# A change to a kernel

A Trainium2 kernel in Tile. Each change is traced through the code before it is run; then its result is given, and at the end why.

## The inputs

From the reference program:

~~~python
D_MODEL = 1024
BATCH = 1
SEQ = 256
DEPTH = 1
N_NSA_HEADS = 8
N_KV_HEADS = 2
GQA_GROUP = N_NSA_HEADS // N_KV_HEADS
HEAD_DIM = 64
NSA_WIDTH = N_NSA_HEADS * HEAD_DIM
KV_WIDTH = N_KV_HEADS * HEAD_DIM
N_BRANCHES = 3
N_GATES = N_BRANCHES * N_NSA_HEADS
CMP_BLOCK = 32
CMP_STRIDE = 16
CMP_HIDDEN = 4 * HEAD_DIM
SLC_BLOCK = 64
SLC_TOPK = 16
N_LOCAL_BLOCKS = 2
WINDOW = 512
Q_BLOCK = 128
GMLP_WIDTH = D_MODEL - NSA_WIDTH
N_GMLP_GROUPS = 8
GMLP_GROUP_DIM = GMLP_WIDTH // N_GMLP_GROUPS
GMLP_CHUNK = 128
IN_WIDTH = NSA_WIDTH + 6 * KV_WIDTH + N_GATES + 2 * GMLP_WIDTH
D_FF = ((8 * D_MODEL + 3 * 256 - 1) // (3 * 256)) * 256
N_BUCKETS = 32
REL_MAX_DISTANCE = 128
RMS_EPS = 1e-6
LN_EPS = 1e-5
gather_blocks = jax.vmap(jax.vmap(lambda blocks, ix: blocks[ix]))
CHUNK = 64
EPS = 1e-6
ATTN_HEADS = 16
Q_RANK = 256
KV_RANK = 128
IDX_HEADS = 16
IDX_DIM = 64
TOPK_MAX = 256
NUM_BUCKETS = 32
MAX_DISTANCE = 128
D_INNER = 2 * D_MODEL
SSD_HEADDIM = 64
SSD_GROUPS = 8
def setup_inputs(seed=0):
    out = dict(first_inputs(seed))
    for name, value in second_inputs(seed + 1).items():
        if name != "x":
            out[name + "_2"] = value
    return out
def setup_inputs(seed=0):
    import zlib
    import numpy as np
    out = dict(_drawn_inputs(seed))
    spreads = {}
    factors = {'cmp_pos_k': 8.0,
     'gmlp_ln_b': 6.46,
     'ada_b_2': 2.821,
     'pre_norm_mix_2': 3.737,
     'post_norm_mix_2': 6.491,
     'pre_norm_ffn_2': 4.632,
     'post_norm_ffn_2': 6.746,
     'q_norm_2': 8.0,
     'kv_norm_2': 8.0,
     'rel_bias_2': 7.071,
     'kidx_norm_2': 8.0,
     'conv_b_2': 8.0,
     'd_skip_2': 200.0,
     'ssd_norm_2': 6.615}
    for name, (base, spread) in spreads.items():
        noise = np.random.default_rng([zlib.crc32(name.encode()), seed]).standard_normal(out[name].shape)
        drawn = base * np.exp(spread * noise) if base else spread * noise
        out[name] = jnp.asarray(drawn.astype(out[name].dtype))
    for name, factor in factors.items():
        out[name] = (out[name] * factor).astype(out[name].dtype)
    return out
~~~

## The kernel

This version passes the check below. Parts that the changes do not touch are left out, as marked.

~~~python
import math
from contextlib import ExitStack, contextmanager
import numpy as np
import concourse.bass as bass
import concourse.tile as tile
from concourse import mybir
from concourse.masks import make_identity
F32 = mybir.dt.float32
F32R = mybir.dt.float32r
BF = mybir.dt.bfloat16
I32 = mybir.dt.int32
AF = mybir.ActivationFunctionType
OP = mybir.AluOpType
AX = mybir.AxisListType
PSUM = bass.MemoryType.PSUM
DRAM = bass.MemoryType.DRAM
P = 128
S = 256
D = 1024
DFF = 2816
BIG = 1e30
START1 = [0, 1, 2, 3, 4, 5, 6, 7, 8, 9, 10, 11, 12, 13, 14, 15, 16, 19, 21, 24, 27, 31, 35, 40, 46, 52,
          59, 67, 77, 87, 99, 113]
START2 = [0, 1, 2, 3, 4, 5, 6, 7, 8, 12, 16, 23, 32, 46, 64, 91]
QUEUED = (mybir.EngineType.Activation, mybir.EngineType.DVE, mybir.EngineType.SP)
GELU_A = math.sqrt(0.044715)
GELU_B = math.sqrt(2.0 / math.pi)
CH = 1024
# ... lines 29 to 42 stand in the diff
    for m in range(383):
        n = m - 127
        if n < 0:
            hot[32, m] = BIG
        else:
            hot[np.searchsorted(START1, n, side="right") - 1, m] = -1.0
    hot[32, 383] = BIG
    tri = np.zeros((P, 2 * S + 3 * P + 8 + 2 + 8 + 32), np.float32)
    p = np.arange(P)[:, None]
    l = np.arange(S)[None, :]
    tri[:, 0:S] = p <= l
# ... lines 54 to 78 left out
def body(tc, I, O):
    nc = tc.nc
    v, s, g, pe, sy = nc.vector, nc.scalar, nc.gpsimd, nc.tensor, nc.sync
    ctx = ExitStack()
    cnt = [0]
    def nm(x):
        cnt[0] += 1
        return f"{x}_{cnt[0]}"
    def pool(name, bufs=1, space=None, side=None):
        kw = {"reuse_waits": "tile"}
        if space is not None:
            kw["space"] = space
            if space is DRAM:
                kw = {"space": space}
        if side:
            kw["side"] = side
        return tc.tile_pool(name=name, bufs=bufs, **kw)
    cst = ctx.enter_context(pool("cst"))
    per = ctx.enter_context(pool("per"))
    wp = ctx.enter_context(pool("wp"))
    ps = ctx.enter_context(pool("ps", space=PSUM))
    dr = ctx.enter_context(pool("dr", space=DRAM))
    def T(pl, shape, dt=F32, tag=None, bufs=1):
        n = nm(tag or "t")
        return pl.tile(list(shape), dt, name=n, tag=tag or n, bufs=bufs)
    def ma():
        return T(ps, [P, 512], tag="ma", bufs=2)
    def mb():
        return T(ps, [P, 512], tag="mb", bufs=2)
# ... lines 108 to 112 left out
        return T(ps, [P, 512], tag="tr", bufs=2)
    def atb():
        return T(ps, [P, 512], tag="at", bufs=2)
    def scr(n=1024):
        return T(per, [P, 1024], tag="scr", bufs=NSCR)[:, :n]
    def small(w=1, tag="sm", bufs=12):
        return T(per, [P, 2], tag=tag, bufs=bufs)[:, :w]
    def run(gen):
        for _ in gen:
            pass
    def weave(*parts):
        live = [[gen, float(w), 0.0] for gen, w in parts]
        while live:
            e = min(live, key=lambda x: x[2])
            try:
                next(e[0])
                e[2] += 1.0 / e[1]
            except StopIteration:
                live.remove(e)
    def seq(*gens):
        for gn in gens:
            yield from gn
# ... lines 135 to 141 left out
    def queued(engines=QUEUED, marks=None):
        with ExitStack() as st:
            for ins in mark(engines) if marks is None else marks:
                st.enter_context(tc.issue_after(ins))
            yield
    def once(f, *a):
        f(*a)
        yield
    x = T(per, [P, 2, D])
    g8 = T(per, [P, 8])
    s.dma_start(g8, I["norm_mix_pre"].rearrange("o (a p) -> p (o a)", p=P))
    for c in range(2):
        sy.dma_start(x[:, 0, c * 512:(c + 1) * 512], I["x"][0, 0:P, c * 512:(c + 1) * 512])
    def row(src, n, pl=None, tag="row", bufs=2, off=0, eng=None):
        t = T(pl, [P, n], tag=tag, bufs=bufs) if pl else T(per, [P, 1024], tag=tag, bufs=bufs)[:, :n]
        (eng or s).dma_start(t, bass.AP(tensor=src.tensor, offset=src.offset + off, ap=[[0, P], [1, n]]))
# ... lines 158 to 165 left out
    bdmask, bkt, cmask = tri[:, o:o + 8], tri[:, o + 8:o + 10], tri[:, o + 10:o + 18]
# ... lines 167 to 173 left out
    def powm(m):
        r = small(m.shape[-1])
        g.tensor_tensor(r, m, mhalf[:, :m.shape[-1]], op=OP.pow)
        return r
    def rstd_of(ss, n, eps):
        m = small(ss.shape[-1])
        v.tensor_scalar(m, ss, 1.0 / n, eps, op0=OP.mult, op1=OP.add)
        return powm(m)
    def sumsq(src):
        ss = small()
        s.activation(T(per, [P, 512], BF, tag="junk", bufs=1)[:, :src.shape[-1]], src, AF.Square, accum_out=ss)
# ... lines 185 to 189 left out
    def split_ps(pst, dh, dl, scale=None):
        if scale is None:
            return (s.copy(dh, pst), v.tensor_tensor(dl, pst, dh.bitcast(F32), op=OP.subtract))
        else:
            s.mul(dh, pst, scale)
            v.scalar_tensor_tensor(dl, pst, scale, dh.bitcast(F32), op0=OP.mult, op1=OP.subtract)
    def transpose_split(src, t, dh, dl, k0, scale=None):
        n = src.shape[-1] // P
        for a in range(0, n, 4):
            m = min(4, n - a)
            b = trb()
            for i in range(m):
                pe.transpose(b[:, i * P:(i + 1) * P], src[:, (a + i) * P:(a + i + 1) * P], ident)
# ... lines 203 to 205 left out
    def pair(pl, kt, tag):
        return T(pl, [P, kt, S], F32R, tag=tag + "h"), T(pl, [P, kt, S], F32R, tag=tag + "l")
    def wload(src3, shape, extra=(), tag="raw", bufs=None, pl=None):
        raw = T(pl or wp, [P, CH], tag=tag, bufs=bufs or NRAW)[:, :int(np.prod(shape))]
        raw = raw.rearrange("p (a n) -> p a n", a=shape[0])
        if src3 is not None:
            sy.dma_start(raw, src3)
        for d0, d1, src in extra:
            sy.dma_start(raw[:, :, d0:d1], src)
        return raw
    def wsplit(raw, shape):
        n = int(np.prod(shape))
        hi = T(wp, [P, CH], F32R, tag="hi", bufs=NHI)[:, :n].rearrange("p (a n) -> p a n", a=shape[0])
        lo = T(wp, [P, CH], F32R, tag="lo", bufs=NHI)[:, :n].rearrange("p (a n) -> p a n", a=shape[0])
        s.copy(hi, raw)
        v.tensor_tensor(lo, raw, hi.bitcast(F32), op=OP.subtract)
        return hi, lo
    def ktile(W, k0, kn, c0, n):
        return W[k0 * P:(k0 + kn) * P, c0:c0 + n].rearrange("(a p) n -> p a n", p=P)
# ... lines 225 to 228 left out
    def groups(n, sizes):
        out, i = [], 0
        while i < n:
            k = sizes[min(len(out), len(sizes) - 1)]
# ... lines 233 to 235 left out
    def proj(W, c0, n, KT, xT, evac, extra=None, sizes=(2,), bank=ma, pre=None):
        pc = max(1, CH // n)
        while KT % pc:
            pc -= 1
        xh, xl = xT
        accs = [bank()[:, :n], bank()[:, :n]]
        nch = KT // pc
        for grp in groups(nch, sizes):
            ws = {}
            for ci in grp:
                if pre and ci in pre:
                    raw = pre[ci]
                elif extra is None:
                    raw = wload(ktile(W, ci * pc, pc, c0, n), (pc, n))
                else:
                    raw = wload(None, (pc, n), [(d0, d0 + m, ktile(W, ci * pc, pc, cc, m)) for d0, cc, m in extra])
                ws[ci] = wsplit(raw, (pc, n))
            for t in range(2):
                sl = slice(t * P, (t + 1) * P)
                for ci in grp:
                    hi, lo = ws[ci]
                    for k in range(pc):
                        kk = ci * pc + k
                        mm3(accs[t], xh[:, kk, sl], xl[:, kk, sl], hi[:, k], lo[:, k], kk == 0, kk == KT - 1)
                if grp[-1] == nch - 1:
                    evac(t, accs[t])
                yield
    def proj2(W, KT, xT, evac, order=None, sizes=(2,), tail=4):
        ks = order or list(range(KT))
        get = xT if callable(xT) else (lambda k: (xT[0][:, k], xT[1][:, k]))
        accs = [[ma(), ma()], [mb(), mb()]]
        grps = groups(KT - tail, sizes) + [list(range(KT - tail, KT))]
        for grp in grps:
            ws = {ci: wsplit(wload(ktile(W, ks[ci], 1, 0, 1024), (1, 1024)), (1, 1024)) for ci in grp}
            for t in range(2):
# ... lines 271 to 279 left out
                yield
    def projT(W, c0, n, KT, xT, evac, bank=None, wide=True):
        xh, xl = xT
        cols = min(n, max(2 * P if wide else P, CH // KT))
        pc = min(KT, CH // cols)
        b = None
        for f in range(n // P):
            if f * P % cols == 0:
                ws = [wsplit(wload(ktile(W, k0, pc, c0 + f * P, cols), (pc, cols)), (pc, cols))
                      for k0 in range(0, KT, pc)]
# ... lines 290 to 293 left out
            for k in range(KT):
                hi, lo = ws[k // pc]
                pe.matmul(out, hi[:, k % pc, fs], xh[:, k], start=k == 0, stop=False)
                pe.matmul(out, hi[:, k % pc, fs], xl[:, k], start=False, stop=False)
                pe.matmul(out, lo[:, k % pc, fs], xh[:, k], start=False, stop=k == KT - 1)
            if f % 2 == 1:
                evac(f - 1, b)
                yield
    def residual(t, accs, prow32, grow, shift, xT, want_r):
        ss = [sumsq(a) for a in accs]
        halves = [slice(c * 512, (c + 1) * 512) for c in range(2)]
        xgs = [scr() for _ in range(2)]
        v.tensor_tensor(xgs[0][:, :512], accs[0], prow32[:, halves[0]], op=OP.mult)
        r = rstd2(ss[0], ss[1], D, 1e-6)
        v.tensor_tensor(xgs[1][:, :512], accs[1], prow32[:, halves[1]], op=OP.mult)
        s2 = []
        for c, cs in enumerate(halves):
            v.scalar_tensor_tensor(x[:, t, cs], xgs[c][:, :512], r, x[:, t, cs], op0=OP.mult, op1=OP.add)
            if xT is not None:
                s2.append(sumsq(x[:, t, cs]))
        if xT is None:
            return None
        for c, cs in enumerate(halves):
            xgs[c] = xgs[c][:, 512:]
            if c == 1:
                r2 = rstd2(s2[0], s2[1], D, 1e-6)
            v.tensor_tensor(xgs[c], x[:, t, cs], grow[:, cs], op=OP.mult)
            if want_r:
                transpose_split(xgs[c], t, *xT, 4 * c)
        r32 = T(per, [P, 1], tag="r32", bufs=4)
        v.tensor_scalar(r32, r2, 32.0, None, op0=OP.mult)
        if not want_r:
            for c in range(2):
                cs = slice(c * 512, (c + 1) * 512)
                v.scalar_tensor_tensor(xgs[c], xgs[c], r32, shift[:, cs], op0=OP.mult, op1=OP.add)
                transpose_split(xgs[c], t, *xT, 4 * c)
        return r32
    def row32(src, off=0):
        t = row(src, D, off=off)
        v.tensor_scalar(t, t, 32.0, None, op0=OP.mult)
        return t
    def ffn(xT, w_up, w_down, rs, evac):
        with pool("ffn") as fp:
            hT = pair(fp, 22, "hT")
            pt = {}
            for t in range(2):
                if rs:
                    pt[t] = (T(per, [P, 1], tag="rfa", bufs=2), T(per, [P, 1], tag="rfb", bufs=2))
# ... lines 342 to 347 left out
            def finish(c0, n):
                def f(t, a):
                    if rs and c0 == 0:
                        prep(t)
                    a0, a1 = pt[t] if rs else (0.5, 0.5)
# ... lines 353 to 356 left out
                    v.scalar_tensor_tensor(w, w, a1, a, op0=OP.mult, op1=OP.mult)
# ... lines 358 to 361 left out
            def finishT(f0):
                def f(_, b):
# ... lines 364 to 396 left out
            yield from proj(w_up, 0, 512, 8, xT, keep, sizes=(4,))
            yield from proj(w_up, DFF, 512, 8, xT, finish(0, 512), sizes=(4,), bank=mb)
            nt = NT1 if rs else NT2
            for c0 in range(4, nt, 4):
                n = min(4, 22 - c0) * P
                yield from proj(w_up, c0 * P, n, 8, xT, keep)
                yield from proj(w_up, DFF + c0 * P, n, 8, xT, finish(c0, n), bank=mb)
            for f0 in range(nt, 22, 2):
                yield from projT(w_up, f0 * P, 2 * P, 8, xT, keepT, ma)
                yield from projT(w_up, DFF + f0 * P, 2 * P, 8, xT, finishT(f0), mb)
            yield from proj2(w_down, 22, hT, evac)
    def gelu2(out, a, sq_scale, th_scale):
        t = scr()
        s1, s2 = t[:, :512], t[:, 512:]
        s.activation(s1, a, AF.Square, scale=sq_scale)
        v.scalar_tensor_tensor(s2, s1, 1.0, a, op0=OP.add, op1=OP.mult)
        s.activation(s1, s2, AF.Tanh, scale=th_scale)
        v.scalar_tensor_tensor(out, s1, 1.0, a, op0=OP.add, op1=OP.mult)
    c8 = T(cst, [P, 8])
    th8 = T(cst, [P, 8])
    def conditioning():
        s.dma_start(tri, I["c_tri"])
        s.dma_start(c8, I["c_2"].rearrange("o (a p) -> p (o a)", p=P))
        s.activation(th8, c8, AF.Tanh, scale=0.5)
# ... lines 421 to 430 stand in the diff
            else:
                v.scalar_tensor_tensor(acc, raw, cc, acc, op0=OP.mult, op1=OP.add)
            if k < 7:
                yield
        def quarters(src, off=0):
            t = scr(256)
            s.dma_start(t, bass.AP(tensor=src.tensor, offset=src.offset + off, ap=[[256, 4], [0, 32], [1, 256]]))
            return t
        m = quarters(I["ada_b_2"], j * D)
        gain = {1: "pre_norm_mix_2", 2: "post_norm_mix_2", 4: "pre_norm_ffn_2", 5: "post_norm_ffn_2"}.get(j)
        b = atb()[:, :256]
        for c in range(4):
            pe.matmul(b[c * 32:(c + 1) * 32], ones[:, 0:32], acc[:, c * 256:(c + 1) * 256], start=True, stop=True)
        v.tensor_tensor(m, b, m, op=OP.add)
        if gain:
            gr = quarters(I[gain])
            v.scalar_tensor_tensor(m, m, 1.0 if j in (1, 4) else 0.0, gr, op0=OP.add, op1=OP.mult)
            if j in (2, 5):
                v.tensor_scalar(m, m, 32.0, None, op0=OP.mult)
        s.dma_start(mods[j:j + 1, :].rearrange("o (c n) -> (o c) n", c=4), m[0:P:32])
        yield
    def mod_row(j, pl=None, tag="row", bufs=2):
        return row(mods[j, :], D, pl, tag, bufs)
    W = I["w_in"][0]
    first = {ci: wload(ktile(W, 2 * ci, 2, 512, 512), (2, 512)) for ci in range(2)}
    sy.dma_start(x[:, 1], I["x"][0, P:S, :])
    xT = pair(per, 8, "xT")
    r1 = {}
    def first_x(t):
        for a in (0, 4):
            b = trb()
            for i in range(4):
                pe.transpose(b[:, i * P:(i + 1) * P], x[:, t, (a + i) * P:(a + i + 1) * P], ident)
            xg = scr(512).rearrange("p (a n) -> p a n", a=4)
            v.tensor_tensor(xg, b.rearrange("p (a n) -> p a n", a=4),
                            g8[:, a:a + 4, None].to_broadcast([P, 4, P]), op=OP.mult)
            after = split_ps(xg, *(z[:, a:a + 4, t * P:(t + 1) * P] for z in xT))
        return after
    def first_rstd(t):
        r = rstd2(sumsq(x[:, t, :512]), sumsq(x[:, t, 512:]), D, 1e-6)
        rr = T(per, [P, 8], tag="r1", bufs=2)
        for i, f in enumerate((1.0, -0.125, 0.5, GELU_A, GELU_B)):
# ... lines 473 to 478 stand in the diff
        qT = T(ap, [P, 4, S])
        kT = T(ap, [P, 4, 2, S])
        gate = T(ap, [P, 2, 24])
        kds = {}
        def ev_q(t, a):
            q_sb = scr(512)
            s.activation(q_sb, a, AF.Copy, scale=r1[t][:, 1:2])
            b = trb()
            for i in range(4):
                pe.transpose(b[:, i * P:(i + 1) * P], q_sb[:, i * P:(i + 1) * P], ident)
            v.tensor_copy(qT[:, :, t * P:(t + 1) * P], b.rearrange("p (a n) -> p a n", a=4))
# ... lines 490 to 493 left out
        def tr_k(t, js):
# ... lines 495 to 499 left out
            for i, j in enumerate(js):
                s.copy(kT[:, j, :, t * P:(t + 1) * P],
# ... lines 502 to 518 left out
        def compress(j, pos, w1, w2):
            p16 = T(aw, [16, P], tag="p16", bufs=1)
            s.dma_start(p16, pos.rearrange("(a b) d -> a (b d)", b=2))
# ... lines 522 to 527 left out
            for par in range(2):
                hp = slice(par * 64, par * 64 + 64)
                for gg in range(2):
                    src = kT[hp, j, gg, :].rearrange("p (b k r) -> p r k b", r=2, k=8)
                    for hf in range(2):
                        v.tensor_tensor(X[hp, hf * 8:hf * 8 + 8, gg, 0:15],
                                        src[:, par, :, hf:hf + 15],
                                        posT[hp, hf * 8:hf * 8 + 8, None].to_broadcast([64, 8, 15]), op=OP.add)
            yield
            acc = atb()[:, :256]
            w1r = w1.rearrange("(a p) n -> p a n", p=P)
            for hf in range(4):
                raw = wload(w1r[:, hf * 4:hf * 4 + 4, :], (4, 256), tag="cw", bufs=3, pl=aw)
                for a in range(4):
                    pe.matmul(acc[a * 32:(a + 1) * 32], X[:, hf * 4 + a].rearrange("p g b -> p (g b)"), raw[:, a],
                              start=hf == 0, stop=hf == 3)
                if hf % 2:
                    yield
            parts = scr(256)
            v.tensor_copy(parts, acc)
            pre = atb()[:, :64]
# ... lines 549 to 581 left out
            yield
# ... lines 583 to 585 left out
        def bias_tables():
# ... lines 587 to 592 left out
            b = atb()
            pe.matmul(b[:8, :384], tab, hot, start=True, stop=True)
            v.tensor_copy(fx, b[:8, :384])
            scratch = T(dr, [8, 384])
            s.dma_start(scratch, fx)
            sc = scratch[:, :]
            s.dma_start(B1, bass.AP(tensor=sc.tensor, offset=sc.offset, ap=[[1, P], [384, 8], [1, S]]))
# ... lines 600 to 602 left out
        def attention():
            PTc = T(aw, [P, S], tag="PTc", bufs=1)
            for t in range(2):
                sl = slice(t * P, (t + 1) * P)
                lg = atb()[:, :P]
# ... lines 608 to 615 left out
                v.tensor_tensor(L, L, m8[:, :, None].to_broadcast([P, 8, 16]), op=OP.subtract)
# ... lines 617 to 626 left out
                yield
            spans = ((slice(0, P), P), (slice(P, P + S), S))
            for pr in range(4):
                PT = {}
                for h in (2 * pr, 2 * pr + 1):
# ... lines 632 to 636 left out
                    for br in range(2):
                        lg = atb()
# ... lines 639 to 650 left out
                    for br in range(2):
# ... lines 652 to 657 left out
                        s.copy(PT[h, br], b[:, :P + S])
                    yield
                oT = mb()[:, :S]
                pe.matmul(oT, VBD[:, 2 * pr:2 * pr + 2].rearrange("p h d -> p (h d)"), PTc, start=True, stop=False)
                for br in range(2):
                    for k in range(2):
                        for h in (2 * pr, 2 * pr + 1):
# ... lines 665 to 670 left out
                split_ps(oT, mT[0][:, pr], mT[1][:, pr])
                yield
# ... lines 673 to 692 left out
        def ev_v(t, a):
            if not lnr:
                lnr["g"] = row(I["gmlp_ln_g"], D // 2)
                lnr["b"] = row(I["gmlp_ln_b"], D // 2)
# ... lines 697 to 708 left out
            v.tensor_scalar(z, z, ag[:, 0:1], r_, op0=OP.subtract, op1=OP.mult)
# ... lines 710 to 713 left out
        def gm_fin(t):
            z, gm = zs[t][:, :512], zs[t][:, 512:].rearrange("p (h d) -> p h d", h=8)
            sv = atb()
# ... lines 717 to 723 left out
            yield
        kv = proj(W, 512, 512, 8, xT, ev_kv, pre=first)
        first_x(0)
        with queued():
            next(kv)
        with queued():
            first_x(1)
        with queued():
            next(kv)
            run(kv)
            bias_tables()
# ... lines 735 to 740 stand in the diff
            run(proj(W, 1024, 280, 8, xT, ev_w))
        wa, wf = SCHED["a1"]
        with queued(marks=marks):
            weave((seq(ck, cv, attention()), wa),
                  (seq(once(gmlp_weights), proj(W, 1304, 512, 8, xT, ev_u), proj(W, 1816, 512, 8, xT, ev_v),
                       gm_fin(0), gm_fin(1)), wf))
        prow = row32(I["norm_mix_post"])
        grow = row(I["norm_ffn_pre"], D)
        xT = pair(per, 8, "xT")
        rf = {}
        def ev_o(t, accs):
            rf[t] = residual(t, accs, prow, grow, None, xT, True)
# ... lines 753 to 837 stand in the diff
    mixp = T(bp, [P, 2, 1024])
    dtv = T(bp, [P, 2, 32])
    yz = [T(bp, [P, 2, S], tag="yz", bufs=5) for _ in range(4)]
    cw = T(bp, [P, P + 48])
    W = I["w_in_2"]
    def ev_z(i0):
        def f(f0, b):
            for i in range(2):
                ft = i0 + f0 + i
                src = b[:, i * S:(i + 1) * S]
                h = scr(S)
                s.activation(h, src, AF.Tanh, scale=0.5)
                v.scalar_tensor_tensor(yz[ft // 2][:, ft % 2], h, 1.0, src, op0=OP.add, op1=OP.mult)
        return f
    def ev_th(dst, c):
        def f(t, a):
            s.activation(dst[t][:, c:c + 512], a, AF.Tanh, scale=0.5)
        return f
    def zproj(f0, n):
        return projT(W, 464 + f0 * P, n * P, 8, xT, ev_z(f0), ma if f0 < NZ else None, wide=False)
    def conv_prep(pl):
        cv = T(pl, [P, S], tag="cva", bufs=2)
# ... lines 860 to 867 left out
    def conv(f, pst, out, pl):
        a = T(pl, [P, S], tag="cva", bufs=3 if pl is sps[0] else 2)
# ... lines 870 to 874 left out
        h = scr(S) if pl is not sps[0] else T(pl, [P, S], tag="cvh", bufs=2)
# ... lines 876 to 879 left out
    def ssd_in(g2, pl):
        if g2 % 4 == 0:
            bc, xs = (T(bp, [P, 4, S], tag="b0", bufs=2) for _ in range(2))
        else:
            bc, xs = (T(sps[0], [P, 4, S], tag=n) for n in ("bc", "xs"))
        st[g2] = (bc, xs)
        def ev_conv(dst, f0c, d0):
            def f(f0, b):
                for i in range(2):
                    conv(f0c + f0 + i, b[:, i * S:(i + 1) * S], dst[:, d0 + f0 + i], pl)
            return f
        bank = None if pl is sps[0] else ma
        for j in range(2):
            yield from projT(W, 4560 + 1024 * j + g2 * P, 256, 8, xT, ev_conv(bc, 16 + 8 * j + g2, 2 * j), bank, wide=False)
        yield from projT(W, 2512 + 2 * g2 * P, 512, 8, xT, ev_conv(xs, 2 * g2, 0), bank, wide=False)
        z0 = max(NZ, 2 * g2)
        if z0 < 2 * g2 + 4:
            yield from zproj(z0, 2 * g2 + 4 - z0)
    latg = pool("lat")
    ap = latg.__enter__()
    qnT = pair(ap, 2, "qn")
    kvT = T(ap, [P, S])
    kiT = [T(ap, [P, S], F32R) for _ in range(2)]
# ... lines 903 to 906 left out
    def ev_lat(t, a):
# ... lines 908 to 922 left out
        s.copy(kvT[:, sl], b[:, 256:384])
        split_ps(b[:, 384:512], kiT[0][:, sl], kiT[1][:, sl])
    def indexer():
        qi = pair(ap, 8, "mT")
        def ev_qi(f0, b):
            for i in range(2):
                h, l = slice(i * 64, i * 64 + 64), slice(64 - i * 64, 128 - i * 64)
                src = b[h].rearrange("p (a n) -> p a n", a=2)
                hi = qi[i][h, f0:f0 + 2]
                s.copy(hi, src)
                v.tensor_tensor(qi[i][l, f0:f0 + 2], src, hi.bitcast(F32), op=OP.subtract)
        yield from projT(I["w_qidx_2"], 0, 1024, 2, qnT, ev_qi, mb)
        for t in range(2):
            sl = slice(t * P, (t + 1) * P)
            acc = T(ap, [P, S], tag="acc", bufs=2)
            for h in (0, 1, 4, 5, 8, 9, 12, 13):
                b = atb()
                for i in range(2):
                    for j in range(2):
                        pe.matmul(b[:, i * S:(i + 1) * S], qi[h % 2][:, h // 2 + i, sl], kiT[j], start=j == 0,
                                  stop=j == 1)
                r = T(ap, [P, 4, S], tag="bq", bufs=3)[:, 0:2].rearrange("p a n -> p (a n)")
                s.activation(r, b, AF.Relu)
                for i in range(2):
                    w = wix[:, t, h + 2 * i:h + 2 * i + 1]
                    if h + i == 0:
                        v.tensor_scalar(acc, r[:, :S], w, None, op0=OP.mult)
                    else:
                        v.scalar_tensor_tensor(acc, r[:, i * S:(i + 1) * S], w, acc, op0=OP.mult, op1=OP.add)
                yield
            de = scr(512)
            d, e = de[:, :S], de[:, S:]
            v.tensor_scalar(d, pmat[:, 0], pcol[:, 0, t:t + 1], 64.0, op0=OP.subtract, op1=OP.mult)
            v.scalar_tensor_tensor(d, pmat[:, 2], pcol[:, 2, t:t + 1], d, op0=OP.subtract, op1=OP.add)
            v.tensor_scalar(e, d, 0.0, -3e38, op0=OP.is_gt, op1=OP.mult)
            v.tensor_tensor(acc, acc, e, op=OP.add)
            for i in range(8):
                m8 = T(ap, [P, 8], tag="m8", bufs=2)
                v.max(m8, acc)
                v.match_replace(acc, m8, acc, -3.4e38)
                if i % 2:
                    yield
            v.tensor_scalar(acc, acc, -3.39e38, BIG, op0=OP.is_gt, op1=OP.mult)
            v.tensor_scalar(d, d, 0.0, BIG, op0=OP.is_gt, op1=OP.mult)
            msk[t] = T(ap, [P, S], tag="msk", bufs=2)
            v.tensor_tensor(msk[t], acc, d, op=OP.max)
    msk = {}
    def latent_v():
        raw = wload(I["w_uv_2"].rearrange("h c d -> c h d"), (16, 64))
        for t in range(2):
            for c in range(2):
                b = mb()
                pe.matmul(b, kvT[:, t * P:(t + 1) * P], raw[:, c * 8:(c + 1) * 8].rearrange("p h d -> p (h d)"),
                          start=True, stop=True)
                s.copy(kvu[:, t, c * 512:(c + 1) * 512], b)
        yield
    mTp = []
    def heads():
        mT = pair(ap, 8, "mT")
        mTp.append(mT)
        for h4 in range(0, 16, 4):
            bias = [T(ap, [P, 4, S], tag="bq", bufs=3) for _ in range(2)]
            for t in range(2):
                sy.dma_start(bias[t], bias_dr[t, :, h4:h4 + 4, :])
                v.tensor_tensor(bias[t], bias[t], msk[t][:, None, :].to_broadcast([P, 4, S]), op=OP.add)
            qT = {}
            def ev_uq(f0, b):
                qT[f0] = T(ap, [P, 2, S], tag="qT", bufs=3)
                s.mul(qT[f0], b.rearrange("p (a n) -> p a n", a=2), -(128.0 ** -0.5))
            run(projT(I["w_uq_2"], h4 * P, 512, 2, qnT, ev_uq, mb))
            for pr in range(2):
                PT = {}
                for h in (2 * pr, 2 * pr + 1):
                    lg = atb()
                    L = T(ap, [P, 2, S], tag="L", bufs=2)
                    mn = T(ap, [P, 2], tag="mn", bufs=4)
                    dn = T(ap, [P, 2], tag="dn", bufs=4)
                    for t in range(2):
                        pe.matmul(lg[:, t * S:(t + 1) * S], qT[2 * pr][:, h % 2, t * P:(t + 1) * P], kvT, start=True, stop=True)
                    for t in range(2):
                        v.tensor_tensor_reduce(out=L[:, t], in0=lg[:, t * S:(t + 1) * S], in1=bias[t][:, h], scale=1.0,
                                               scalar=3e38, op0=OP.add, op1=OP.min, accum_out=mn[:, t:t + 1])
                        s.activation(L[:, t], L[:, t], AF.Exp, bias=mn[:, t:t + 1], scale=-1.0,
                                     accum_out=dn[:, t:t + 1])
                    v.reciprocal(dn, dn)
                    b = trb()
                    for t in range(2):
                        v.tensor_scalar(L[:, t], L[:, t], dn[:, t:t + 1], None, op0=OP.mult)
                        for k in range(2):
                            pe.transpose(b[:, k * S + t * P:k * S + (t + 1) * P], L[:, t, k * P:(k + 1) * P], ident)
                    PT[h] = T(ap, [P, 2, S], tag="PT", bufs=3)
                    s.copy(PT[h], b.rearrange("p (a n) -> p a n", a=2))
                    yield
                oT = mb()[:, :S]
                for k in range(2):
                    for h in (2 * pr, 2 * pr + 1):
                        hh = h4 + h
# ... lines 1020 to 1038 stand in the diff
    gproj = [proj(W, 6640 + c, 512, 8, xT, ev_th([mixp[:, 0], mixp[:, 1]], c)) for c in (0, 512)]
    thb = [T(per, [P, 1024], tag="row", bufs=2) for _ in range(2)]
    gb = [proj(W, 7664 + c, 512, 8, xT, ev_th(thb, c)) for c in (0, 512)]
# ... lines 1042 to 1048 stand in the diff
            v.scalar_tensor_tensor(mixp[:, t, cs], mixp[:, t, cs], 1.0, accs[c], op0=OP.add, op1=OP.mult)
    wo_attn = proj2(I["w_o_attn_2"], 8, mTp[0], ev_ya)
    run(wo_attn)
    atg.__exit__(None, None, None)
    latg.__exit__(None, None, None)
    spg = pool("ssd")
    sp = spg.__enter__()
    dtb = row(I["dt_bias_2"], 32, sp, "dtb", 1)
    alr = row(I["a_log_2"], 32, sp, "alr", 1)
    dt = T(sp, [P, 2, 32])
    apos = T(sp, [P, 2, 32])
    dth = T(sp, [P, 2, 32])
    cdr = T(dr, [P, S])
    sps[0] = sp
    yz += [T(sp, [P, 2, S], tag="yz2", bufs=4) for _ in range(4)]
    nh = T(sp, [P, 16])
    dsk = T(sp, [P, 16])
    def ssd_rows():
        v.tensor_scalar(nh, cw[:, P + 32:P + 48], 0.5, None, op0=OP.mult)
        for i in range(2):
            src = I["d_skip_2"]
            s.dma_start(dsk[i * 64:(i + 1) * 64],
                        bass.AP(tensor=src.tensor, offset=src.offset + i, ap=[[0, 64], [2, 16]]),
                        allow_slow_non_contiguous=True)
        v.tensor_scalar(dsk, dsk, 0.5, None, op0=OP.mult)
    def steps():
        z1, z2, z3 = (T(sp, [P, 2, 32]) for _ in range(3))
# ... lines 1076 to 1098 left out
        b = atb()
# ... lines 1100 to 1104 left out
        b = atb()
# ... lines 1106 to 1109 left out
    def ssd_core(g2):
# ... lines 1111 to 1120 left out
        yield
        sq = {}
        for hg in range(2):
# ... lines 1124 to 1127 left out
            for c in range(2):
                sy.dma_start(E0[c * 64:(c + 1) * 64],
                             bass.AP(tensor=cd.tensor, offset=cd.offset + (c * 32 + hh) * S,
                                     ap=[[0, 64], [S, 4], [1, S]]))
                sy.dma_start(E1[c * 64:(c + 1) * 64],
                             bass.AP(tensor=cd.tensor, offset=cd.offset + ((c + 2) * 32 + hh) * S + P,
# ... lines 1134 to 1139 left out
            b = atb()
# ... lines 1141 to 1148 left out
            yield
            f0 = 2 * gg
            ys = T(sp, [P, 2, S], tag="ys", bufs=2)
            for pp in range(2):
                b = atb()[:, :S]
                for par in range(2):
                    i = 2 * pp + par
# ... lines 1156 to 1158 left out
                v.scalar_tensor_tensor(ys[:, pp], xs[:, 2 * hg + pp], dsk[:, f0 + pp:f0 + pp + 1], b, op0=OP.mult,
# ... lines 1160 to 1164 left out
            yield
        b = atb()[:, :S]
# ... lines 1167 to 1172 left out
        yield
    ssd_rows()
    steps()
    run(gb[0])
    for g2 in (0, 2, 4):
        parts = [ssd_in(g2 + 2, sp)]
        if g2 == 0:
            parts = gb[1:] + parts
        weave((seq(*parts), 1.0), (ssd_core(g2), SW))
    rssl = []
    def norm_y():
        b = atb()
# ... lines 1185 to 1190 left out
    def get_y(k):
        if k not in yk:
            for i in range(k, k + 2):
                src = yz[k // 2][:, i % 2]
# ... lines 1195 to 1197 left out
                s.activation(hi[:, i % 2], src, AF.Copy, scale=nh[:, i:i + 1])
                v.scalar_tensor_tensor(lo[:, i % 2], src, nh[:, i:i + 1], hi[:, i % 2].bitcast(F32), op0=OP.mult,
                                       op1=OP.subtract)
# ... lines 1201 to 1203 left out
    def ev_yb(t, accs):
        if not mxT:
            mxT["h"] = [T(sp, [P, 4, S], F32R, tag=tag) for tag in ("bc", "xs")]
            mxT["l"] = [T(bp, [P, 4, S], F32R, tag="b0", bufs=2) for _ in range(2)]
# ... lines 1208 to 1215 left out
    for n in YN:
        next(core)
        steps_of(wo_ssd, n)
    run(core)
    norm_y()
    run(wo_ssd)
    gq = mod_row(2)
    scale = mod_row(4)
    shift = mod_row(3, sp, "E0", 2)
    xT = pair(per, 8, "xT")
    def ev_o2(t, accs):
        residual(t, accs, gq, scale, shift, xT, False)
    run(proj2(I["w_out_2"], 8, lambda k: (mxT["h"][k // 4][:, k % 4], mxT["l"][k // 4][:, k % 4]), ev_o2))
    spg.__exit__(None, None, None)
    b2g.__exit__(None, None, None)
    post = {}
    def ev_f(t, accs):
        if not post:
            post[0] = mod_row(5)
        residual(t, accs, post[0], None, None, None, False)
        for c, eng in enumerate((sy, s)):
            cs = slice(c * 512, (c + 1) * 512)
            eng.dma_start(O["out"][0, t * P:(t + 1) * P, cs], x[:, t, cs])
    with pool("f2", side="right") as fp2:
        wa, wd = SCHED["f2"]
        weave((ffn(xT, I["w_ffn_in_2"], I["w_ffn_out_2"], None, ev_f), wa),
              (seq(*(ada(j, fp2) for j in SCHED["f2ada"])), wd))
    ctx.close()
_INS = ["x", "rel_bias", "norm_mix_pre", "norm_mix_post", "norm_ffn_pre", "norm_ffn_post", "w_in", "cmp_pos_k",
        "cmp_w1_k", "cmp_w2_k", "cmp_pos_v", "cmp_w1_v", "cmp_w2_v", "gmlp_ln_g", "gmlp_ln_b", "gmlp_w_s",
        "gmlp_b_s", "w_out", "w_gate_up", "w_down", "c_2", "positions_2", "ada_w_2", "ada_b_2", "pre_norm_mix_2",
        "post_norm_mix_2", "pre_norm_ffn_2", "post_norm_ffn_2", "w_in_2", "q_norm_2", "kv_norm_2", "w_uq_2",
        "w_uv_2", "rel_bias_2", "w_qidx_2", "kidx_norm_2", "conv_w_2", "conv_b_2", "dt_bias_2", "a_log_2",
        "d_skip_2", "ssd_norm_2", "w_o_attn_2", "w_o_ssd_2", "w_out_2", "w_ffn_in_2", "w_ffn_out_2"]
def kernel(**inputs):
# ... lines 1251 to 1256 left out
    for n, a in named.items():
        arrays[f"in_{n}_dram"] = a
        aps[n] = nc.dram_tensor(f"in_{n}_dram", a.shape, mybir.dt.from_np(a.dtype), kind="ExternalInput").ap()
    out = nc.dram_tensor("out_0_dram", (1, S, D), F32, kind="ExternalOutput").ap()
# ... lines 1261 to 1264 left out
~~~

## The check

Each version is built for the chip and then run in the instruction-level simulator with its race detector on. The run must end, and the outputs must be finite and agree with the reference within bounds. A version can fail by a data race, a semaphore race, a deadlock, NaN or inf, wrong values, a read of memory that it has not written, or a refusal by the build. The simulator fills memory that was never written with NaN and refuses most reads of bytes that still belong to an earlier tile. Tile gives a tile its slot at its first write; tiles of one tag take their slots in the order in which the code first writes them, while other ready work may be reordered; a deadlock over slots is found when the kernel is built.

## Change 1, to the kernel above

~~~diff
--- before.py
+++ after.py
@@ -29,14 +29,13 @@
 NRAW = 6
 NHI = 4
 NSCR = 3
-KBN = (8, 2)
 NZ = 8
 NZ0 = 4
 NT1 = 8
 NT2 = 4
 YN = (0, 1, 2, 1, 2)
 SW = 0.6
-SCHED = {"a1": (2.0, 1.08), "f1": (3.0, 2.4), "f1ada": (1, 0, 2, 4, 3), "a2": (2.0, 0.63), "f2": (3.0, 1.45),
+SCHED = {"a1": (2.0, 1.08), "f1": (3.0, 2.4), "a2": (2.0, 0.63), "f2": (3.0, 1.45),
          "f2ada": (5,)}
 def shape_constants():
     hot = np.zeros((33, 384), np.float32)
@@ -421,10 +420,11 @@
         v.scalar_tensor_tensor(th8, th8, 1.0, c8, op0=OP.add, op1=OP.mult)
         v.tensor_scalar(c8, th8, 0.5, None, op0=OP.mult)
     mods = T(dr, [6, D])
-    def ada(j, pl, bufs=2):
+    def ada(j, pl=None):
         acc = T(per, [P, 1024], tag="ada", bufs=1)
+        own = dict(tag="araw", bufs=2, pl=pl) if pl else {}
         for k in range(8):
-            raw = wload(ktile(I["ada_w_2"], k, 1, j * D, D), (1, 1024), tag="araw", bufs=bufs, pl=pl)[:, 0]
+            raw = wload(ktile(I["ada_w_2"], k, 1, j * D, D), (1, 1024), **own)[:, 0]
             cc = c8[:, k:k + 1]
             if k == 0:
                 v.tensor_scalar(acc, raw, cc, None, op0=OP.mult)
@@ -473,6 +473,74 @@
             v.tensor_scalar(rr[:, i:i + 1], r, 32.0 * f, None, op0=OP.mult)
         v.scalar_tensor_tensor(rr[:, 5:6], r, 256.0, r, op0=OP.mult, op1=OP.mult)
         r1[t] = rr
+    ppg = pool("pp", side="right")
+    pp = ppg.__enter__()
+    pos = I["positions_2"]
+    def pos_parts(dst_hi, dst_lo, dst_md, src):
+        n = src.shape[-1]
+        ti = T(pp, [P, S], I32, tag="pi", bufs=2)[:, :n]
+        v.tensor_single_scalar(ti, src, 12, op=OP.arith_shift_right)
+        v.tensor_copy(dst_hi, ti)
+        ti = T(pp, [P, S], I32, tag="pi", bufs=2)[:, :n]
+        v.tensor_single_scalar(ti, src, 4095, op=OP.bitwise_and)
+        v.tensor_copy(dst_lo, ti)
+        t2 = T(pp, [P, S], I32, tag="pi", bufs=2)[:, :n]
+        v.tensor_single_scalar(t2, ti, 6, op=OP.arith_shift_right)
+        v.tensor_copy(dst_md, t2)
+    pmat = T(per, [P, 3, S])
+    pcol = T(per, [P, 3, 2])
+    relc = T(pp, [P, 2, S], BF)
+    rel_dr = T(dr, [S, S], BF)
+    tp = T(pp, [P, 3, 64], BF)
+    def pos_prep():
+        pr = T(pp, [P, S], I32, tag="pi", bufs=2)
+        s.dma_start(pr, bass.AP(tensor=pos.tensor, offset=pos.offset, ap=[[0, P], [1, S]]))
+        pos_parts(pmat[:, 0], pmat[:, 1], pmat[:, 2], pr)
+        pc = T(pp, [P, 2], I32)
+        s.dma_start(pc, pos.rearrange("o (a p) -> p (o a)", p=P))
+        pos_parts(pcol[:, 0], pcol[:, 1], pcol[:, 2], pc)
+        tb = T(pp, [P, 4, 16])
+        g.memset(tb, 0.0)
+        for i in range(4):
+            s.dma_start(tb[i * 32:(i + 1) * 32, i, :], I["rel_bias_2"])
+        tbf = tb.rearrange("p a h -> p (a h)")
+        v.tensor_scalar(tp[:, 0], tbf, -1.0, None, op0=OP.mult)
+        rem = T(pp, [P, 64])
+        v.scalar_tensor_tensor(rem, tbf, -1.0, tp[:, 0], op0=OP.mult, op1=OP.subtract)
+        v.tensor_copy(tp[:, 1], rem)
+        v.tensor_tensor(tp[:, 2], rem, tp[:, 1], op=OP.subtract)
+        for k in range(2):
+            a = T(pp, [P, S], tag="ra", bufs=1)
+            b_ = T(pp, [P, S], tag="rb", bufs=1)
+            v.tensor_scalar(a, pmat[:, 0], pcol[:, 0, k:k + 1], -4096.0, op0=OP.subtract, op1=OP.mult)
+            v.tensor_scalar(b_, pmat[:, 1], pcol[:, 1, k:k + 1], -1.0, op0=OP.subtract, op1=OP.mult)
+            v.tensor_tensor(a, a, b_, op=OP.add)
+            v.tensor_scalar(relc[:, k], a, 120.0, -120.0, op0=OP.min, op1=OP.max)
+        s.dma_start(rel_dr[:, :].rearrange("(k p) q -> p k q", p=P), relc)
+    bias_dr = T(dr, [2, P, 16, S])
+    def key_bias():
+        for k in range(2):
+            dst = [T(rp, [P, 16, P], tag="kb", bufs=2) for _ in range(2)]
+            for kk in range(0, 32, 8):
+                rb = T(rp, [P, 8, S], BF, tag="rb8", bufs=2)
+                rd = rel_dr[:, :]
+                g.dma_start(rb, bass.AP(tensor=rd.tensor, offset=rd.offset + (k * P + kk * 4) * S,
+                                        ap=[[8 * S, 4], [0, 32], [1, 8 * S]]))
+                oh = T(rp, [P, 8, S], BF, tag="oh", bufs=1)
+                v.tensor_scalar(oh, rb, bkt[:, 0:1], bkt[:, 1:2], op0=OP.max, op1=OP.min)
+                v.tensor_tensor(rb, oh, rb, op=OP.is_equal)
+                yield
+                for t in range(2):
+                    b = atb()
+                    for i in range(8):
+                        for j in range(3):
+                            pe.matmul(b[:, i * 64:(i + 1) * 64], rb[:, i, t * P:(t + 1) * P], tp[:, j], start=j == 0,
+                                      stop=j == 2)
+                    s.copy(dst[t][:, :, kk * 4:kk * 4 + 32].rearrange("p h (i j) -> p h i j", i=4),
+                           b.rearrange("p (j i h) -> p h i j", h=16, i=4))
+                    if kk == 24:
+                        s.dma_start(bias_dr[t, :, :, k * P:(k + 1) * P], dst[t])
+                    yield
     with pool("a1") as ap, pool("a1w") as aw:
         W = I["w_in"][0]
         vs = T(ap, [P, 2, 2, 128])
@@ -735,6 +803,7 @@
             run(proj(W, 0, 512, 8, xT, ev_q))
             marks = mark()
             conditioning()
+            pos_prep()
             ck = compress(0, I["cmp_pos_k"][0], I["cmp_w1_k"][0], I["cmp_w2_k"][0])
             cv = compress(1, I["cmp_pos_v"][0], I["cmp_w1_v"][0], I["cmp_w2_v"][0])
             next(ck)
@@ -753,85 +822,20 @@
         run(proj2(I["w_out"][0], 8, mT, ev_o, order=[4, 5, 6, 7, 0, 1, 2, 3]))
     rpg = pool("rp", side="right")
     rp = rpg.__enter__()
-    pos = I["positions_2"]
-    def pos_parts(dst_hi, dst_lo, dst_md, src):
-        n = src.shape[-1]
-        ti = T(rp, [P, S], I32, tag="pi", bufs=2)[:, :n]
-        v.tensor_single_scalar(ti, src, 12, op=OP.arith_shift_right)
-        v.tensor_copy(dst_hi, ti)
-        ti = T(rp, [P, S], I32, tag="pi", bufs=2)[:, :n]
-        v.tensor_single_scalar(ti, src, 4095, op=OP.bitwise_and)
-        v.tensor_copy(dst_lo, ti)
-        t2 = T(rp, [P, S], I32, tag="pi", bufs=2)[:, :n]
-        v.tensor_single_scalar(t2, ti, 6, op=OP.arith_shift_right)
-        v.tensor_copy(dst_md, t2)
-    pmat = T(per, [P, 3, S])
-    pcol = T(per, [P, 3, 2])
-    relc = T(rp, [P, 2, S], BF)
-    rel_dr = T(dr, [S, S], BF)
-    tp = T(rp, [P, 3, 64], BF)
-    def pos_prep():
-        pr = T(rp, [P, S], I32, tag="pi", bufs=2)
-        s.dma_start(pr, bass.AP(tensor=pos.tensor, offset=pos.offset, ap=[[0, P], [1, S]]))
-        pos_parts(pmat[:, 0], pmat[:, 1], pmat[:, 2], pr)
-        pc = T(rp, [P, 2], I32)
-        s.dma_start(pc, pos.rearrange("o (a p) -> p (o a)", p=P))
-        pos_parts(pcol[:, 0], pcol[:, 1], pcol[:, 2], pc)
-        tb = T(rp, [P, 4, 16])
-        g.memset(tb, 0.0)
-        for i in range(4):
-            s.dma_start(tb[i * 32:(i + 1) * 32, i, :], I["rel_bias_2"])
-        tbf = tb.rearrange("p a h -> p (a h)")
-        v.tensor_scalar(tp[:, 0], tbf, -1.0, None, op0=OP.mult)
-        rem = T(rp, [P, 64])
-        v.scalar_tensor_tensor(rem, tbf, -1.0, tp[:, 0], op0=OP.mult, op1=OP.subtract)
-        v.tensor_copy(tp[:, 1], rem)
-        v.tensor_tensor(tp[:, 2], rem, tp[:, 1], op=OP.subtract)
-        for k in range(2):
-            a = T(rp, [P, S], tag="ra", bufs=1)
-            b_ = T(rp, [P, S], tag="rb", bufs=1)
-            v.tensor_scalar(a, pmat[:, 0], pcol[:, 0, k:k + 1], -4096.0, op0=OP.subtract, op1=OP.mult)
-            v.tensor_scalar(b_, pmat[:, 1], pcol[:, 1, k:k + 1], -1.0, op0=OP.subtract, op1=OP.mult)
-            v.tensor_tensor(a, a, b_, op=OP.add)
-            v.tensor_scalar(relc[:, k], a, 120.0, -120.0, op0=OP.min, op1=OP.max)
-        s.dma_start(rel_dr[:, :].rearrange("(k p) q -> p k q", p=P), relc)
-    bias_dr = T(dr, [2, P, 16, S])
-    def key_bias():
-        for k in range(2):
-            dst = [T(rp, [P, 16, P], tag="kb", bufs=2) for _ in range(2)]
-            for kk in range(0, 32, 8):
-                rb = T(rp, [P, 8, S], BF, tag="rb8", bufs=2)
-                rd = rel_dr[:, :]
-                sy.dma_start(rb, bass.AP(tensor=rd.tensor, offset=rd.offset + (k * P + kk * 4) * S,
-                                         ap=[[8 * S, 4], [0, 32], [1, 8 * S]]))
-                oh = T(rp, [P, 8, S], BF, tag="oh", bufs=1)
-                v.tensor_scalar(oh, rb, bkt[:, 0:1], bkt[:, 1:2], op0=OP.max, op1=OP.min)
-                v.tensor_tensor(rb, oh, rb, op=OP.is_equal)
-                yield
-                for t in range(2):
-                    b = atb()
-                    for i in range(8):
-                        for j in range(3):
-                            pe.matmul(b[:, i * 64:(i + 1) * 64], rb[:, i, t * P:(t + 1) * P], tp[:, j], start=j == 0,
-                                      stop=j == 2)
-                    s.copy(dst[t][:, :, kk * 4:kk * 4 + 32].rearrange("p h (i j) -> p h i j", i=4),
-                           b.rearrange("p (j i h) -> p h i j", h=16, i=4))
-                    if kk == 24:
-                        s.dma_start(bias_dr[t, :, :, k * P:(k + 1) * P], dst[t])
-                    yield
     prow = row32(I["norm_ffn_post"])
     mrow = {}
     xT2 = {}
     def ev_f1(t, accs):
         if not mrow:
             mrow["g"] = mod_row(1)
-            mrow["s"] = mod_row(0, rp, "ms", 1)
+            mrow["s"] = mod_row(0)
             xT2[0] = pair(per, 8, "xT")
         residual(t, accs, prow, mrow["g"], mrow["s"], xT2[0], False)
-    pos_prep()
     wa, wd = SCHED["f1"]
     weave((ffn(xT, I["w_gate_up"][0], I["w_down"][0], rf, ev_f1), wa),
-          (seq(*(ada(j, rp) for j in SCHED["f1ada"])), wd))
+          (seq(ada(1, rp), ada(0, rp), key_bias(), ada(2, rp)), wd))
+    rpg.__exit__(None, None, None)
+    ppg.__exit__(None, None, None)
     xT = xT2[0]
     b2g = pool("b2")
     bp = b2g.__enter__()
@@ -1020,19 +1024,11 @@
                         pe.matmul(oT[h % 2 * 64:h % 2 * 64 + 64], kvu[:, k, hh * 64:hh * 64 + 64], PT[h][:, k],
                                   start=k == 0, stop=k == 1)
                 split_ps(oT, mT[0][:, h4 // 2 + pr], mT[1][:, h4 // 2 + pr])
-    kbg = key_bias()
-    next(kbg)
     def steps_of(gen, n):
         for _ in range(n):
             if next(gen, 1) is not None:
                 break
-    lat = proj(W, 0, 496, 8, xT, ev_lat, extra=[(0, 0, 464), (464, 6608, 32)], sizes=(4,))
-    for n in KBN:
-        steps_of(kbg, n)
-        steps_of(lat, 1)
-    run(lat)
-    run(kbg)
-    rpg.__exit__(None, None, None)
+    run(proj(W, 0, 496, 8, xT, ev_lat, extra=[(0, 0, 464), (464, 6608, 32)], sizes=(4,)))
     atg = pool("at2")
     ap = atg.__enter__()
     kvu = T(ap, [P, 2, 1024])
@@ -1042,7 +1038,8 @@
     run(zproj(0, NZ0))
     conv_prep(ap)
     wa, wf = SCHED["a2"]
-    weave((seq(indexer(), latent_v(), heads()), wa), (seq(zproj(NZ0, NZ - NZ0), *gproj, ssd_in(0, ap)), wf))
+    weave((seq(indexer(), latent_v(), heads()), wa), (seq(zproj(NZ0, NZ - NZ0), *gproj, ssd_in(0, ap)), wf),
+          (seq(ada(4), ada(3)), wf * 0.4))
     def ev_ya(t, accs):
         for c in range(2):
             cs = slice(c * 512, (c + 1) * 512)
~~~

### Trace

1. The diff, hunk by hunk.
- Constants: `KBN` goes; `SCHED` loses `"f1ada"`.
- `ada(j, pl=None)`: with a pool it loads into tag "araw", bufs 2; without one it uses `wload`'s defaults, pool `wp`, tag "raw", bufs `NRAW` = 6.
- Before `a1`: pool "pp" opens on the right side. It holds "pi", "ra", "rb", `relc`, `tp` and `tb`. `pos_prep` and `key_bias` are defined here, and the `rb` load moves from `sy` to `g`.
- `pos_prep()` is called just after `conditioning()`.
- In f1: `mrow["s"] = mod_row(0)` replaces `mod_row(0, rp, "ms", 1)`. The side part of the weave becomes `ada(1, rp), ada(0, rp), key_bias(), ada(2, rp)`. Then rp and pp close.
- At the lat stage: the `kbg` interleave is gone and a plain `run(proj(...))` remains.
- In a2: a third weave part `seq(ada(4), ada(3))`, weight `wf * 0.4`.

2. Names first. Is anything removed still read? `KBN` was read only in the deleted loop, and `SCHED["f1ada"]` only in the deleted weave line. `steps_of` stays, and is used later for `wo_ssd`. `rp` inside `key_bias` is a closure name, bound by `rp = rpg.__enter__()` before the generator first runs. `bias_dr`, `pmat` and `pcol` are bound before the indexer. Names are in order.

3. Pool nesting on the right side: pp opens, rp opens, `rpg.__exit__`, then `ppg.__exit__`. That is last in, first out. "f2" opens on the right long after. Left pools a1 and b2 nest independently.

4. `pos_prep` at its new place. It reads `pos` by DMA and writes its own tiles. Tag "pi", bufs 2: `pr` takes slot 0, the first `ti` slot 1, and the second `ti` waits for the first's `tensor_copy`. `t2` needs `pr`'s slot, and `pr` was last read by the `bitwise_and` just issued, so it frees. The second call reads `pc`, an untagged tile, so it holds no "pi" slot. `tb` is zeroed in full by `g.memset(tb, 0.0)` before the four row loads. No circular wait arises here.

5. `rb` from GpSimd: source and destination are both BF, so no cast is involved; the Trainium skill's DMA page allows plain DMAs from GpSimd. The source is `rel_dr`, written by the `s.dma_start` in `pos_prep`; the DRAM tile is tracked, so the read waits for that DMA's completion. `bkt` is part of `tri`, loaded in `conditioning()`, which comes before any `key_bias` trip.

6. Space: pp adds about 2 KiB for "pi", 2 KiB for "ra" and "rb", 1 KiB for `relc`, 384 B for `tp`, 256 B for `tb`, 256 B for `rem` and 8 B more to the a1 phase. The a1 total cannot be formed, since many tiles are left out. In f1 the sum of pp and rp stays near the old rp, less the 4 KiB of "ms".

7. The moved shift row. Which tag does it now use? `mod_row(j, pl=None, tag="row", bufs=2)` calls `row(mods[j, :], D, pl, tag, bufs)`, which makes `T(per, [P, 1024], tag="row", bufs=2)`. Count the "row" tiles of f1 in first-write order:
- `prow = row32(I["norm_ffn_post"])`: slot A, once the older norm rows are released.
- `mrow["g"] = mod_row(1)`: slot B.
- `mrow["s"] = mod_row(0)`: no third slot, so it needs A or B freed.
The old code put this tile in rp under "ms", so only two were live.

8. Could A or B be released in time? A tile is released after all its accessors. `prow` is read in `residual(0, ...)` by `accs[0] * prow` and `accs[1] * prow`, and again in `residual(1, ...)`, because `ev_f1` passes the same `prow` for both t. `mrow["g"]` is likewise read for both t. So the shift DMA waits at least for the two t = 1 `v.tensor_tensor(xgs[...], accs[...], prow32[...])` instructions, or for t = 1's reads of the gain, which come later.

9. Can the scheduler run the t = 1 reads of `prow` early, so the wait is merely long? They read PSUM tiles of their own: `accs = [[ma(), ma()], [mb(), mb()]]`, so the banks do not block. Their outputs are `xgs = [scr() for _ in range(2)]`, with tag "scr" and bufs `NSCR` = 3.
- t = 0: `xgs[0]` and `xgs[1]` take two scr slots. The later `xgs[c] = xgs[c][:, 512:]` is the second half of the same tile. With `want_r` False both live until `v.scalar_tensor_tensor(xgs[c], xgs[c], r32, shift[:, cs], ...)` and the `transpose_split` after it. Both operations follow the read of `shift`.
- t = 1: `xgs[0]` can take the third slot. `xgs[1]` needs a fourth, so it waits for a t = 0 tile to be released.

10. The ring, written out: the shift DMA waits for the release of `prow`; `prow` waits for t = 1's `xgs[1]` multiply; that multiply waits for a scr slot; the scr slot waits for t = 0's add of `shift`; that add waits for the shift DMA. If slot B were to serve instead, t = 1's second `grow` multiply (c = 1) depends on the second half of `x[:, 1]`, which depends on the same blocked `xgs[1]`. Both alternatives close the ring.

11. Does an exit exist in the left-out lines? Lines 158 to 165 hold the rest of `row`, but the tile call with its bufs is printed above them. The evac call in `proj2` stands in lines 271 to 279, but `ev_f1` must be called for t = 0 and t = 1 under any form of it. Other scr users, such as `quarters` in `ada`, can only take slots, not add them. First writes in one tag keep code order, so t = 1's tiles cannot overtake t = 0's.

12. A comparison supports the count: at the later residual, `gq` and `scale` use "row", while `shift = mod_row(3, sp, "E0", 2)` is kept elsewhere, so never more than two live rows.

13. The remaining places. In a2, `ada` uses "ada", "raw", scr and "at" only, so it adds no row. `ada(4)` and `ada(3)` write `mods` rows before `mod_row(4)` and `mod_row(3)` read them. Rows 1, 0 and 2 are written in f1. In the f1 weave, `ev_f1` reads rows 1 and 0 as `ada(1)` and `ada(0)` lead the sequence; they have few yields each, ahead of the long ffn. `bias_dr` is complete before the heads.

14. Weighing: the three live tiles in a two-slot tag, joined with three scr slots, form a wait cycle on every schedule. It is a slot cycle, so it should appear while the kernel is built, before any simulated value. A space refusal in a1 remains possible but unshown. The forecast is a deadlock over the "row" and "scr" slots.

Verdict before the run: it deadlocks (chance of passing: 4 in 100).

### Result

The version deadlocked.

~~~text
DeadlockException: Deadlock detected!
Tile row_681_3668 (needed by I-3669, InstDMACopy from kernel.py::156) is waiting for a slot of tag 'row' of pool 'per' (bufs=2); all of that tag's slots are held by row_369_1551, row_680_3666.
Tile scr_707_3775 (needed by I-3781, InstTensorTensor from kernel.py::307) is waiting for a slot of tag 'scr' of pool 'per' (bufs=3); all of that tag's slots are held by scr_688_3678, scr_689_3679, scr_706_3774.
Tile hi_797_4101 (needed by I-4103, InstTensorCopy from kernel.py::219) is waiting for a slot of tag 'hi' of pool 'wp' (bufs=4); all of that tag's slots are held by hi_754_3944, hi_757_3951, hi_760_3958, hi_763_3965.
Tile raw_826_4297 (needed by I-4298, InstDMACopy from kernel.py::211) is waiting for a slot of tag 'raw' of pool 'wp' (bufs=6); all of that tag's slots are held by raw_796_4099, raw_800_4130, raw_805_4166, raw_809_4197, raw_818_4243, raw_822_4266.
If the tiles on a line above must be live at the same time, raise bufs= for their tag or give some of them another tag.
  line 1258, in kernel: with tile.TileContext(nc) as tc:
~~~

## Trying a fix

Steps 7 to 10 found this. The shift row is row_681_3668, shut out by row_369_1551 and row_680_3666; scr_707_3775 waits for scr_688_3678, scr_689_3679 and scr_706_3774. The line `mrow["s"] = mod_row(0)` set it off; a place outside tag "row" is needed.

~~~diff
--- before.py
+++ after.py
@@ -829,5 +829,5 @@
         if not mrow:
             mrow["g"] = mod_row(1)
-            mrow["s"] = mod_row(0)
+            mrow["s"] = mod_row(0, rp, "ms", 1)
             xT2[0] = pair(per, 8, "xT")
         residual(t, accs, prow, mrow["g"], mrow["s"], xT2[0], False)
~~~

With its own "ms" slot in `rp`, the shift DMA waits for neither row, so the t = 0 adds finish and release the scr tiles. The slot adds 4 KiB to f1, bringing `pp` plus `rp` back to about the old `rp`. Risks left are the 7 KiB or so of `pp` beside a1, and a hidden fault in the a2 weave, whose side part takes no "row" tile. Both look small. Chance of passing: 86 in 100.

The patched version passed the check.

The run confirms that a separate "ms" slot ends the deadlock and that `pp` fits beside a1; it was not run on a chip. The patch cures the fault and adds no order, giving up only the change's saving of 4 KiB in f1. The forecast's "7 KiB or so of `pp`" is high: step 6's tiles sum to about 5.9 KiB. Another place to mend is the count itself: three slots for tag "row" would also give the shift row a slot, at 4 KiB more in pool `per`, which stays open for the whole kernel. That was not run, and the printed code does not show whether the space is there.

## Why change 1 failed

The deciding rule is that a tag needs a slot for each tile that must be live together, since a slot is released only after its tile's last access. It follows from Tile's slot rules and the bufs counts in the code. Before the change the shift row had its own slot in `rp`, so t = 0 could finish and release its scratch tiles before t = 1 needed them.

On a chip. The build stops while the instructions are being ordered, so no program exists and nothing reaches a chip.

The trace in hindsight. Steps 7 to 10 decided it, and they hold. Step 6 left the a1 space total open, and step 14 kept a refusal possible; the patched version keeps pool "pp" in place and passed, so that doubt is closed. Step 11 rested on left-out lines for the `proj2` call of `evac`, and the message bears its conclusion out. The run showed no second fault.

To carry over. When a tile moves from its own tag to a shared default tag, count the tiles of that tag live across both calls of the evacuation function, then follow what each waiting reader needs, including slots of its scratch tag.
